# A change to a kernel

A Trainium2 kernel in raw Bass. Each change is traced through the code before it is run; then its result is given, and at the end why.

## The inputs

From the reference program:

~~~python
D_MODEL = 1024
BATCH = 1
SEQ = 1024
DEPTH = 1
GMLP_WIDTH = D_MODEL
GMLP_GROUPS = 8
GMLP_GROUP_DIM = GMLP_WIDTH // GMLP_GROUPS
GMLP_CHUNK = 128
HGRN_HEADS = 8
HGRN_DK = 128
HGRN_DV = D_MODEL // HGRN_HEADS
HGRN_KEY_WIDTH = HGRN_HEADS * HGRN_DK
HGRN_VAL_WIDTH = HGRN_HEADS * HGRN_DV
HGRN_CHUNK = 64
HGRN_SCALE = HGRN_DK ** -0.5
N_BRANCHES = 2
D_FF = -(-(8 * D_MODEL) // (3 * 256)) * 256
IN_SIZES = (GMLP_WIDTH, GMLP_WIDTH, HGRN_KEY_WIDTH, HGRN_KEY_WIDTH,
            HGRN_VAL_WIDTH, HGRN_VAL_WIDTH, D_MODEL, D_MODEL)
IN_WIDTH = sum(IN_SIZES)
NORM_EPS = 1e-6
kernel_name = "gmlp_hgrn2_gated_hybrid_block"
_drawn_inputs = setup_inputs
def setup_inputs(seed: int = 0) -> dict:
    key = jax.random.key(seed)
    ks = jax.random.split(key, 16)
    f32 = jnp.float32
    def normal(k, shape, scale):
        return jax.random.normal(k, shape, f32) * scale
    return {
        "x": normal(ks[0], (BATCH, SEQ, D_MODEL), 1.0),
        "norm_mix_g": 1.0 + normal(ks[1], (DEPTH, D_MODEL), 0.05),
        "w_in": normal(ks[2], (DEPTH, D_MODEL, IN_WIDTH), D_MODEL ** -0.5),
        "gmlp_ln_g": 1.0 + normal(ks[3], (DEPTH, GMLP_WIDTH), 0.05),
        "gmlp_ln_b": normal(ks[4], (DEPTH, GMLP_WIDTH), 0.02),
        "gmlp_w_s": normal(ks[5], (DEPTH, GMLP_GROUPS, GMLP_CHUNK, GMLP_CHUNK), GMLP_CHUNK ** -0.5),
        "gmlp_b_s": 1.0 + normal(ks[6], (DEPTH, GMLP_GROUPS, GMLP_CHUNK), 0.1),
        "hgrn_lb_table": normal(ks[7], (DEPTH + 1, HGRN_KEY_WIDTH), 0.5),
        "hgrn_norm_g": 1.0 + normal(ks[8], (DEPTH, HGRN_DV * HGRN_HEADS), 0.05),
        "w_branch_a": normal(ks[9], (DEPTH, GMLP_WIDTH, D_MODEL), GMLP_WIDTH ** -0.5),
        "w_branch_b": normal(ks[10], (DEPTH, HGRN_VAL_WIDTH, D_MODEL), HGRN_VAL_WIDTH ** -0.5),
        "w_out": normal(ks[11], (DEPTH, D_MODEL, D_MODEL), D_MODEL ** -0.5),
        "norm_ffn_g": 1.0 + normal(ks[12], (DEPTH, D_MODEL), 0.05),
        "w_gate_up": normal(ks[13], (DEPTH, D_MODEL, 2 * D_FF), D_MODEL ** -0.5),
        "w_down": normal(ks[14], (DEPTH, D_FF, D_MODEL), D_FF ** -0.5),
        "norm_final_g": 1.0 + normal(ks[15], (D_MODEL,), 0.05),
    }
def setup_inputs(seed=0):
    import zlib
    import numpy as np
    out = dict(_drawn_inputs(seed))
    spreads = {}
    factors = {'gmlp_ln_g': 4.974,
     'gmlp_ln_b': 24.535,
     'hgrn_norm_g': 3.755,
     'gmlp_b_s': 2.959,
     'norm_ffn_g': 2.784}
    for name, (base, spread) in spreads.items():
        noise = np.random.default_rng([zlib.crc32(name.encode()), seed]).standard_normal(out[name].shape)
        drawn = base * np.exp(spread * noise) if base else spread * noise
        out[name] = __import__('jax').numpy.asarray(drawn.astype(out[name].dtype))
    for name, factor in factors.items():
        out[name] = (out[name] * factor).astype(out[name].dtype)
    return out
~~~

## The kernel

This version passes the check below. Parts that the changes do not touch are left out, as marked.

~~~python
from contextlib import ExitStack
import concourse.bass as bass
from concourse import mybir
F32 = mybir.dt.float32
F32R = mybir.dt.float32r
I32 = mybir.dt.int32
ACT = mybir.ActivationFunctionType
ALU = mybir.AluOpType
P = 128
T = 1024
H = T // 2
D = 1024
KC = D // P
HEADS = 8
CH = 64
NCH = T // CH
NSC = T // P
D_FF = -(-(8 * D) // (3 * 256)) * 256
FC = D_FF // P
EPS = 1e-6
DK_SCALE = float(P) ** -0.5
PARTS = [8, 7, 7]
assert sum(PARTS) == FC
N_HEAD = 0
N_GATE_B = N_HEAD + 4 * HEADS
N_OUT_B = N_GATE_B + KC
N_V = N_OUT_B + KC
N_U = N_V + KC
N_GATE_A = N_U + KC
N_MERGE = N_GATE_A + 2 * KC
N_PART = []
# ... lines 32 to 35 left out
N_BLOCKS = _n
POOL_SQUARES = 3
V_MIX, V_LB0, V_LB1, V_HG, V_LNG, V_LNB, V_FFN, V_FIN = range(8)
def build(nc, x_t, w_stream, vectors, w_spatial, b_spatial, out_t):
    with ExitStack() as ctx:
        def sb(name, shape, dt=F32, stack=ctx):
            return stack.enter_context(nc.sbuf_tensor(name, shape, dt))
        def sem(name):
            return ctx.enter_context(nc.semaphore(name))
# ... lines 45 to 54 left out
        inv_rms = sb("inv_rms", [P, T])
# ... lines 56 to 66 left out
        def alias(name, shape, dt=F32):
            with nc.sbuf_tensor(name, shape, dt) as t:
                return t
# ... lines 70 to 78 left out
            def hb(name, shape=(P, T)):
                return sb(name, list(shape), F32, heads)
# ... lines 81 to 102 left out
        proj = [ctx.enter_context(nc.psum_tensor(f"proj{i}", [P, T], F32)) for i in range(2)]
        ps_a = ctx.enter_context(nc.psum_tensor("ps_a", [P, T], F32))
        ps_b = ctx.enter_context(nc.psum_tensor("ps_b", [P, T], F32))
        w_loaded = [sem(f"w_loaded{i}") for i in range(2)]
        w_hi_ready, w_lo_ready = sem("w_hi_ready"), sem("w_lo_ready")
        proj_done = sem("proj_done")
# ... lines 109 to 128 left out
        qry_ready, dec_ready, dec2_ready = sem("qry_ready"), sem("dec_ready"), sem("dec2_ready")
        exp_mid, exp_out = sem("exp_mid"), sem("exp_out")
        k_mid_ready, q_mid_ready = sem("k_mid_ready"), sem("q_mid_ready")
        k_end_ready, q_cum_ready = sem("k_end_ready"), sem("q_cum_ready")
        k_out_ready, q_sc_ready = sem("k_out_ready"), sem("q_sc_ready")
        i_feat_ready, i_tok_ready, k_tok_ready = sem("i_feat_ready"), sem("i_tok_ready"), sem("k_tok_ready")
        i_turned, k_turned = sem("i_turned"), sem("k_turned")
# ... lines 136 to 160 left out
        def f32(ap):
            return ap.bitcast(F32)
        def chunks(t2d):
            return t2d.rearrange("p (c t) -> p c t", t=CH)
        def later(k):
            return not isinstance(k, int) or k > 0
        def stepped(engine, count, body):
            body(0)
            with engine.Fori(1, count) as k:
                body(k)
        halves = [slice(0, H), slice(H, T)]
        def supers(t2d):
            return t2d.rearrange("p (c t) -> p c t", t=P)
        tail_tokens = [slice(0, H), slice(H, H + H // 2), slice(H + H // 2, T)]
        last_parts = PARTS[-1]
        n_tail = N_PART[-1] + 2 * last_parts
        def tail_weight(c):
            if c < 2:
                return w_hi[c][:, 0:last_parts, :], w_lo[c][:, 0:last_parts, :]
            return tuple(t[:, c - 2, 0:last_parts * P].rearrange("p (k n) -> p k n", n=P) for t in (ffn_hi, h_lo))
        def tail_bank(q, s):
            return proj[q // 2 % 2][:, q % 2 * H:q % 2 * H + (s.stop - s.start)]
        act_before = [sum(PARTS[:i]) for i in range(len(PARTS))]
        @block.sync
# ... lines 185 to 200 left out
        def _(pool):
# ... lines 202 to 220 left out
            nc.gpsimd.affine_select(out=spatial_t[:], in_=spatial_t[:], compare_op=ALU.is_ge, fill=0.0, base=0,
                                    pattern=[[0, KC], [1, P]], channel_multiplier=-1).then_inc(const_ready, 1)
            pool.wait_ge(proj_done, 2 * N_V)
            pool.dma_start(b_bcast[:].rearrange("p g t -> p (g t)"),
                           b_spatial.broadcast_to([P, KC * P])).then_inc(bsp_loaded, 16)
            pool.wait_ge(proj_done, 2 * N_MERGE)
            for c in range(KC):
                pool.dma_start(resid[:, c, :], x_t[:, c, :]).then_inc(x_again[c], 16)
        @block.scalar
        def _(act):
            def split_hi(n, i):
                act.wait_ge(w_loaded[i], 8 * (n - i) + 16)
                if not isinstance(n, int) or n >= 2:
                    act.wait_ge(proj_done, 2 * n - 2)
                nc.scalar.copy(w_hi[i][:], w_raw[i][:]).then_inc(w_hi_ready, 1)
            def rms_guess(s, count):
                act.wait_ge(ve_ready, count)
                nc.scalar.activation(inv_rms[:, s], work[0][:, s], ACT.Abs_reciprocal_sqrt).then_inc(r0_ready, 1)
            act.wait_ge(const_ready, 1)
            nc.scalar.copy(ones_r[:], ones[:]).then_inc(ones_rounded, 1)
            act.wait_ge(vec_loaded, 16)
            for c in range(KC):
                act.wait_ge(x_loaded[c], 16)
                nc.scalar.activation(h_hi[:, c, :], x_in[:, c, :], ACT.Copy,
                                     scale=vecs[:, V_MIX, c:c + 1]).then_inc(h_hi_ready, 1)
                if c == 0:
                    split_hi(0, 0)
                if c == 2:
                    act.wait_ge(lb_step, 3)
                    nc.scalar.activation(lb_tmp[:, 1:3, :], lb_tmp[:, 1:3, :], ACT.Exp).then_inc(lb_exp, 1)
                if c == 3:
                    split_hi(1, 1)
                for q in range(POOL_SQUARES, KC):
                    if c == min(q + 1, KC - 1):
                        nc.scalar.activation(squares[:, q, :], x_in[:, q, :], ACT.Square).then_inc(sq_ready, 1)
            split_hi(2, 0)
            rms_guess(slice(0, T), 1)
            def gate_b(c):
                act.wait_ge(gb_scaled, c + 1)
                nc.scalar.activation(merged[:, c, :], merged[:, c, :], ACT.Sigmoid).then_inc(gate_b_ready, 1)
            def head(h, own=True):
                n = 4 * h
                small = later(h)
                if later(h):
                    split_hi(n + 1, 1)
                if small:
                    split_hi(n + 2, 0)
                if own:
                    act.wait_ge(f_scaled, h + 1)
                    nc.scalar.activation(fgt[:], fgt[:], ACT.Sigmoid).then_inc(sig_ready, 1)
                    act.wait_ge(key_ready, h + 1)
                    nc.scalar.activation(fgt[:], fgt[:], ACT.Ln).then_inc(logf_ready, 1)
                else:
                    gate_b(0)
                if own:
                    act.wait_ge(last_ready, h + 1)
                    if small:
                        act.wait_ge(q_sc_ready, 2 * h)
                    nc.scalar.activation(dec[:], chunks(cum[:])[:, :, CH - 1], ACT.Exp).then_inc(dec_ready, 1)
                    if small:
                        act.wait_ge(diag_done, h)
                    nc.scalar.activation(k_mid[:], fgt[:], ACT.Exp, scale=-1.0).then_inc(exp_mid, 1)
                    nc.scalar.activation(q_mid[:], fgt[:], ACT.Exp).then_inc(exp_mid, 1)
                else:
                    gate_b(1)
                split_hi(n + 3, 1)
                if own:
                    if small:
                        act.wait_ge(cross_done, h)
                        act.wait_ge(k_out_ready, 2 * h)
                    nc.scalar.activation(k_end[:], to_last[:], ACT.Exp).then_inc(exp_out, 1)
                    nc.scalar.activation(q_cum[:], cum[:], ACT.Exp).then_inc(exp_out, 1)
                else:
                    gate_b(2)
                if small:
                    act.wait_ge(o_done, h)
                    if not isinstance(h, int) or h >= 2:
                        act.wait_ge(o_ready, h - 1)
                    nc.scalar.activation(o_sq[:], ps_b[:], ACT.Square).then_inc(osq_ready, 1)
                    act.wait_ge(osq_ready, h)
                    nc.scalar.copy(o_sq_hi[:], o_sq[:]).then_inc(osq_hi_ready, 1)
                split_hi(n + 4, 0)
                if small:
                    act.wait_ge(ove_ready, h)
                    nc.scalar.activation(k_tok[:], o_sq[:], ACT.Abs_reciprocal_sqrt).then_inc(or0_ready, 1)
                if own:
                    act.wait_ge(g_scaled, h + 1)
                    nc.scalar.activation(s_gate[:], s_gate[:], ACT.Silu).then_inc(gate_ready, 1)
                else:
                    gate_b(3)
# ... lines 311 to 314 left out
            act.wait_ge(q_sc_ready, 2 * HEADS)
            head(HEADS, own=False)
            act.wait_ge(o_ready, HEADS)
            for k in range(4):
                split_hi(N_GATE_B + 5 + k, 1 - k % 2)
                for j in range(2):
                    nc.scalar.copy(o_hi[:, 2 * k + j, :], o_raw[:, 2 * k + j, :]).then_inc(o_hi_ready, 1)
                gate_b(4 + k)
            with act.Fori(0, KC // 2) as k:
                for i in range(2):
                    split_hi(2 * k + (N_OUT_B + 1 + i), 1 - i)
            def v_pair(k):
                for i in range(2):
                    split_hi(2 * k + (N_V + 1 + i), 1 - i)
                    act.wait_ge(v_scaled, 2 * k + (i + 1))
                    nc.scalar.activation(work[i][:], work[i][:], ACT.Gelu_apprx_tanh).then_inc(vg_ready, 1)
            stepped(act, KC // 2, v_pair)
            def copy_a(g):
                act.wait_ge(a_raw_ready, g + 1)
                nc.scalar.copy(a_hi[:, g, :], work[1][:]).then_inc(a_hi_ready, 1)
            def u_pair(k):
                for i in range(2):
                    g = 2 * k + i
                    split_hi(g + (N_U + 1), 1 - i)
                    if i or later(k):
                        copy_a(g - 1)
                    else:
                        act.wait_ge(stat_step, 1)
                        nc.scalar.activation(ln_r[:], ln_ve[:], ACT.Abs_reciprocal_sqrt).then_inc(ln_r0_ready, 1)
                    act.wait_ge(u_scaled, g + 1)
                    nc.scalar.activation(work[0][:], work[0][:], ACT.Gelu_apprx_tanh).then_inc(ug_ready, 1)
            stepped(act, KC // 2, u_pair)
            def a_step(j):
                split_hi(2 * j + (N_GATE_A + 1), 1)
                if not later(j):
                    copy_a(KC - 1)
                act.wait_ge(ga_scaled, j + 1)
                nc.scalar.activation(work[2][:], work[2][:], ACT.Sigmoid).then_inc(gate_a_ready, 1)
                split_hi(2 * j + (N_GATE_A + 2), 0)
            stepped(act, KC, a_step)
            for c in range(KC):
                act.wait_ge(m_ready, c + 1)
                nc.scalar.copy(h_hi[:, c, :], merged[:, c, :]).then_inc(m_hi_ready, 1)
            for c in range(KC):
                split_hi(c + (N_MERGE + 1), 1 - c % 2)
                act.wait_ge(x1_ready, c + 1)
                nc.scalar.activation(ffn_hi[:, c, :], resid[:, c, :], ACT.Copy,
                                     scale=vecs[:, V_FFN, c:c + 1]).then_inc(ffn_hi_ready, 1)
                if c:
                    act.wait_ge(ssq_step, c)
                nc.scalar.activation(work[1][:], resid[:, c, :], ACT.Square).then_inc(x1_sq, 1)
            for p, parts in enumerate(PARTS):
                def ff_step(j):
                    n = N_PART[p] + 2 * j
                    k = act_before[p] + j
                    split_hi(n + 1, 1)
                    if p == 0 and not later(j):
                        rms_guess(slice(0, T), 2)
                    act.wait_ge(ff_scaled, k + 1)
                    nc.scalar.activation(work[0][:], work[0][:], ACT.Silu).then_inc(silu_ready, 1)
                    split_hi(n + 2, 0)
                    act.wait_ge(act_raw, k + 1)
                    nc.scalar.copy(act_hi[:, j, :], work[1][:]).then_inc(act_hi_ready, 1)
                stepped(act, parts, ff_step)
                n_down = N_PART[p] + 2 * parts
                if p < len(PARTS) - 1:
                    with act.Fori(0, KC // 2) as k:
                        for i in range(2):
                            split_hi(2 * k + (n_down + 1 + i), 1 - i)
            split_hi(n_tail + 1, 1)
            def tail_hi(c):
                act.wait_ge(w_loaded[c % 2], 8 * (n_tail + c - c % 2) + 16)
                nc.scalar.copy(tail_weight(c)[0], w_raw[c % 2][:, 0:last_parts, :]).then_inc(w_hi_ready, 1)
            for c in range(2, 6):
                tail_hi(c)
            act.wait_ge(act_lo_ready, FC)
            for part, s in enumerate(tail_tokens):
                for c in range(KC):
                    q = KC * part + c
                    act.wait_ge(down_ready, KC * (len(PARTS) - 1) + q + 1)
                    if c:
                        act.wait_ge(ssq_step, KC + (KC - 1) * part + c)
                    nc.scalar.activation(work[1][:, s], resid[:, c, s], ACT.Square).then_inc(x1_sq, 1)
                    if q < 2:
                        tail_hi(6 + q)
                    if part and c == 1:
                        rms_guess(tail_tokens[part - 1], 2 + part)
            rms_guess(tail_tokens[-1], 2 + len(tail_tokens))
        @block.vector
        def _(dve):
            def split_lo(n, i):
                dve.wait_ge(w_hi_ready, n + 1)
                if not isinstance(n, int) or n >= 2:
                    dve.wait_ge(proj_done, 2 * n - 2)
                nc.vector.tensor_tensor(w_lo[i][:], w_raw[i][:], f32(w_hi[i][:]), ALU.subtract
                                        ).then_inc(w_lo_ready, 1)
            def inverse_rms(s, count, between=None):
                dve.wait_ge(ssq_done, count)
                nc.vector.tensor_scalar(work[0][:, s], ps_a[:, s], 1.0 / D, EPS, ALU.mult, ALU.add
                                        ).then_inc(ve_ready, 1)
                if between is not None:
                    between()
                dve.wait_ge(r0_ready, count)
                nc.vector.tensor_tensor(work[2][:, s], inv_rms[:, s], inv_rms[:, s], ALU.mult).then_inc(newton, 1)
                dve.wait_ge(newton, 2 * count - 1)
                nc.vector.scalar_tensor_tensor(out=work[2][:, s], in0=work[0][:, s], scalar=-0.5, in1=work[2][:, s],
                                               op0=ALU.mult, op1=ALU.mult).then_inc(newton, 1)
                dve.wait_ge(newton, 2 * count)
                nc.vector.scalar_tensor_tensor(out=inv_rms[:, s], in0=work[2][:, s], scalar=1.5, in1=inv_rms[:, s],
                                               op0=ALU.add, op1=ALU.mult).then_inc(rms_ready, 1)
                dve.wait_ge(rms_ready, count)
            def times_inv_rms(out, i, scaled):
                scale_tile(out, proj[i], scaled)
            def scale_tile(out, ps, scaled):
                nc.vector.tensor_tensor(out, ps[:], inv_rms[:], ALU.mult).then_inc(scaled, 1)
            nc.vector.memset(keep[:], 1.0).then_inc(lb_step, 1)
            nc.vector.memset(scores[:], 0.0).then_inc(lb_step, 1)
# ... lines 432 to 438 left out
            def add_squares(c):
                dve.wait_ge(sq_ready, c - POOL_SQUARES + 1)
                if c > POOL_SQUARES + 1:
                    dve.wait_ge(ssq_first, c - POOL_SQUARES - 1)
                nc.vector.tensor_tensor(squares[:, POOL_SQUARES, :], squares[:, POOL_SQUARES, :],
                                        squares[:, c, :], ALU.add).then_inc(ssq_first, 1)
            for c in range(KC):
                dve.wait_ge(h_hi_ready, c + 1)
                nc.vector.scalar_tensor_tensor(out=h_lo[:, c, :], in0=x_in[:, c, :], scalar=vecs[:, V_MIX, c:c + 1],
                                               in1=f32(h_hi[:, c, :]), op0=ALU.mult, op1=ALU.subtract
                                               ).then_inc(h_lo_ready, 1)
                if c == 0:
                    split_lo(0, 0)
                if c == 3:
                    split_lo(1, 1)
                if c - 1 > POOL_SQUARES + 1:
                    add_squares(c - 2)
            add_squares(KC - 2)
            add_squares(KC - 1)
            dve.wait_ge(sq_pool, 2 * POOL_SQUARES - 1)
            dve.wait_ge(ssq_first, KC - POOL_SQUARES - 1)
            nc.vector.tensor_tensor(squares[:, 0, :], squares[:, 0, :], squares[:, POOL_SQUARES, :], ALU.add
                                    ).then_inc(ssq_first, 1)
            dve.wait_ge(lb_exp, 2)
            nc.vector.tensor_tensor(lb_tmp[:, 3, :], lb_tmp[:, 1, :], lb_tmp[:, 2, :], ALU.add).then_inc(lb_step, 1)
            dve.wait_ge(lb_step, 4)
            nc.vector.reciprocal(lb_tmp[:, 3, :], lb_tmp[:, 3, :]).then_inc(lb_step, 1)
            dve.wait_ge(lb_step, 5)
            nc.vector.tensor_tensor(lb[:], lb_tmp[:, 1, :], lb_tmp[:, 3, :], ALU.mult).then_inc(lb_step, 1)
            dve.wait_ge(lb_step, 6)
            nc.vector.tensor_scalar(one_minus_lb[:], lb[:], -1.0, 1.0, ALU.mult, ALU.add).then_inc(lb_step, 1)
            dve.wait_ge(lb_step, 7)
            inverse_rms(slice(0, T), 1, between=lambda: split_lo(2, 0))
            def head(h, own=True):
                n = 4 * h
                small = later(h)
                if small:
                    split_lo(n + 1, 1)
                if small:
                    dve.wait_ge(i_turned, h)
                    if not isinstance(h, int) or h >= 2:
                        dve.wait_ge(o_ready, h - 1)
                    nc.vector.tensor_copy(i_tok[:], ps_a[:]).then_inc(i_tok_ready, 1)
                dve.wait_ge(proj_done, 2 * n + 2)
                if own:
                    if small:
                        dve.wait_ge(exp_mid, 2 * h)
                    times_inv_rms(fgt[:], 0, f_scaled)
                else:
                    times_inv_rms(merged[:, 0, :], 0, gb_scaled)
                if small:
                    split_lo(n + 2, 0)
                    dve.wait_ge(k_turned, h)
                    nc.vector.tensor_copy(k_tok[:, 0:T - P], ps_b[:, 0:T - P]).then_inc(k_tok_ready, 1)
                if own:
                    dve.wait_ge(sig_ready, h + 1)
                    nc.vector.tensor_scalar(fgt[:], fgt[:], one_minus_lb[:, bass.ds(h, 1)], lb[:, bass.ds(h, 1)], ALU.mult, ALU.add
                                            ).then_inc(f_ready, 1)
                    dve.wait_ge(f_ready, h + 1)
                    nc.vector.tensor_scalar(key[:], fgt[:], -1.0, 1.0, ALU.mult, ALU.add).then_inc(key_ready, 1)
                if own:
                    dve.wait_ge(logf_ready, h + 1)
                    if small:
                        dve.wait_ge(exp_out, 2 * h)
                    nc.vector.tensor_tensor_scan(cum[:], keep[:], fgt[:], 0.0, ALU.mult, ALU.add
                                                 ).then_inc(cum_ready, 1)
                    dve.wait_ge(cum_ready, h + 1)
                    nc.vector.tensor_tensor(chunks(fgt[:]), chunks(cum[:]),
                                            chunks(cum[:])[:, :, CH // 2 - 1:CH // 2].broadcast_to([P, NCH, CH]),
                                            ALU.subtract).then_inc(mid_ready, 1)
                    nc.vector.tensor_tensor(chunks(to_last[:]),
                                            chunks(cum[:])[:, :, CH - 1:CH].broadcast_to([P, NCH, CH]),
                                            chunks(cum[:]), ALU.subtract).then_inc(last_ready, 1)
                if small:
                    dve.wait_ge(ds_done, h)
                    if not isinstance(h, int) or h >= 2:
                        dve.wait_ge(o_done, h - 1)
                    ds = supers(ps_a[:])
                    nc.vector.tensor_copy(state[:, 0, :], ds[:, 0, :]).then_inc(state_step, 1)
                    for c in range(1, NSC - 1):
                        dve.wait_ge(state_step, (NSC - 1) * (h - 1) + c)
                        nc.vector.scalar_tensor_tensor(out=state[:, c, :], in0=state[:, c - 1, :],
                                                       scalar=dec2[:, c:c + 1], in1=ds[:, c, :],
                                                       op0=ALU.mult, op1=ALU.add).then_inc(state_step, 1)
                dve.wait_ge(proj_done, 2 * n + 4)
                if own:
                    if small:
                        dve.wait_ge(q_cum_ready, h)
                    nc.vector.scalar_tensor_tensor(out=qry[:], in0=proj[1][:], scalar=DK_SCALE, in1=inv_rms[:],
                                                   op0=ALU.mult, op1=ALU.mult).then_inc(qry_ready, 1)
                else:
                    times_inv_rms(merged[:, 1, :], 1, gb_scaled)
                if small:
                    dve.wait_ge(const_ready, 3)
                    dve.wait_ge(diag_done, h)
                    nc.vector.copy_predicated(scores[:], causal[:].bitcast(I32)[:, None, :].broadcast_to([P, NSC, P]),
                                              supers(ps_b[:])).then_inc(diag_ready, 1)
                split_lo(n + 3, 1)
                if own:
                    dve.wait_ge(exp_mid, 2 * h + 1)
                    nc.vector.tensor_tensor(k_mid[:], k_mid[:], key[:], ALU.mult).then_inc(k_mid_ready, 1)
                    dve.wait_ge(exp_mid, 2 * h + 2)
                    dve.wait_ge(qry_ready, h + 1)
                    nc.vector.tensor_tensor(q_mid[:], q_mid[:], qry[:], ALU.mult).then_inc(q_mid_ready, 1)
                if small:
                    dve.wait_ge(cross_done, h)
                    dve.wait_ge(diag_ready, h)
                    nc.vector.tensor_copy(scores[0:CH, :, CH:P],
                                          ps_a[0:CH, 0:H].rearrange("p (c t) -> p c t", t=CH)
                                          ).then_inc(cross_ready, 1)
                dve.wait_ge(proj_done, 2 * n + 6)
                if own:
                    if small:
                        dve.wait_ge(i_turned, h)
                    scale_tile(i_feat[:], proj[0] if small else ps_b, i_feat_ready)
                else:
                    times_inv_rms(merged[:, 2, :], 0, gb_scaled)
                if small:
                    dve.wait_ge(osq_hi_ready, h)
                    nc.vector.tensor_tensor(o_sq_lo[:], o_sq[:], f32(o_sq_hi[:]), ALU.subtract
                                            ).then_inc(osq_lo_ready, 1)
                split_lo(n + 4, 0)
                if own:
                    dve.wait_ge(exp_out, 2 * h + 1)
                    nc.vector.tensor_tensor(k_end[:], k_end[:], key[:], ALU.mult).then_inc(k_end_ready, 1)
                    dve.wait_ge(exp_out, 2 * h + 2)
                    nc.vector.tensor_tensor(q_cum[:], q_cum[:], qry[:], ALU.mult).then_inc(q_cum_ready, 1)
                    dve.wait_ge(dec_ready, h + 1)
                    d = dec[:].rearrange("p (c two) -> p c two", two=2)
# ... lines 568 to 577 left out
                    if small:
                        dve.wait_ge(o_done, h)
                    dve.wait_ge(q_cum_ready, h + 1)
                    nc.vector.tensor_tensor(qs[:, :, 1, :], qc[:, :, 1, :],
                                            d[:, :, 0:1].broadcast_to([P, NSC, CH]), ALU.mult).then_inc(q_sc_ready, 1)
                    nc.vector.tensor_tensor(dec2[:], d[:, :, 0], d[:, :, 1], ALU.mult).then_inc(dec2_ready, 1)
                    nc.vector.tensor_copy(qs[:, :, 0, :], qc[:, :, 0, :]).then_inc(q_sc_ready, 1)
                if small:
# ... lines 586 to 601 left out
                    nc.vector.tensor_tensor(o_raw[:, h - 1, :], o_raw[:, h - 1, :], k_tok[:], ALU.mult
                                            ).then_inc(o_ready, 1)
                dve.wait_ge(proj_done, 2 * n + 8)
                if own:
                    times_inv_rms(s_gate[:], 1, g_scaled)
                else:
# ... lines 608 to 610 left out
            with dve.Fori(2, HEADS) as h:
                head(h)
            head(HEADS, own=False)
            with dve.Fori(0, 2) as k:
                for i in range(2):
                    split_lo(2 * k + (N_GATE_B + 5 + i), 1 - i)
                    for j in range(2):
                        c = 4 * k + (2 * i + j)
                        dve.wait_ge(o_hi_ready, c + 1)
                        nc.vector.tensor_tensor(o_lo[:, c, :], o_raw[:, c, :], f32(o_hi[:, c, :]), ALU.subtract
                                                ).then_inc(o_lo_ready, 1)
                    dve.wait_ge(proj_done, 4 * k + (2 * (N_GATE_B + 4 + i) + 2))
                    times_inv_rms(merged[:, 2 * k + (4 + i), :], i, gb_scaled)
            with dve.Fori(0, KC // 2) as k:
                for i in range(2):
                    split_lo(2 * k + (N_OUT_B + 1 + i), 1 - i)
                    dve.wait_ge(proj_done, 4 * k + (2 * (N_OUT_B + i) + 2))
                    dve.wait_ge(gate_b_ready, 2 * k + (i + 1))
                    nc.vector.tensor_tensor(merged[:, 2 * k + i, :], proj[i][:], merged[:, 2 * k + i, :], ALU.mult
                                            ).then_inc(part_ready, 1)
            v_rows = v_tok[:]
            def take_v(j, ps):
                dve.wait_ge(v_turned, j + 1)
                nc.vector.tensor_copy(v_rows[:, j, :, :], supers(ps[:])).then_inc(v_tok_ready, 1)
            def group_stats(part):
                dve.wait_ge(v_tok_ready, 4 * part + 4)
                for t in range(NSC):
                    nc.vector.bn_stats(stats[:, t, part, :], v_rows[:, 4 * part:4 * part + 4, t, :]
                                       ).then_inc(bn_step, 1)
            def v_pair(k):
                for i in range(2):
                    split_lo(2 * k + (N_V + 1 + i), 1 - i)
                    if i or later(k):
                        take_v(2 * k + (i - 1), [ps_b, ps_a][i])
                    else:
                        dve.wait_ge(rowsum_done, 1)
                        dve.wait_ge(bsp_loaded, 16)
                        for g in range(KC):
                            nc.vector.scalar_tensor_tensor(out=mix_bias[:, g, :], in0=supers(ps_b[:])[:, g, :],
                                                           scalar=vecs[:, V_LNB, g:g + 1], in1=b_bcast[:, g, :],
                                                           op0=ALU.mult, op1=ALU.add).then_inc(bias_ready, 1)
                    if isinstance(k, int) and k == KC // 2 - 1 and i == 0:
                        group_stats(0)
                    if later(k):
                        dve.wait_ge(v_turned, 2 * k + (i - 1))
                    dve.wait_ge(proj_done, 4 * k + (2 * (N_V + i) + 2))
                    times_inv_rms(work[i][:], i, v_scaled)
            stepped(dve, KC // 2 - 1, v_pair)
# ... lines 659 to 692 left out
            def u_pair(k):
                for i in range(2):
                    g = 2 * k + i
                    split_lo(g + (N_U + 1), 1 - i)
                    if i or later(k):
                        mix(g - 1, [ps_b, ps_a][i])
                    else:
# ... lines 700 to 704 left out
                    nc.vector.tensor_tensor(supers(work[2][:]), supers(work[2][:]),
                                            ln_r[:, :, None].broadcast_to([P, NSC, P]), ALU.mult
                                            ).then_inc(z_ready, 1)
                    dve.wait_ge(proj_done, 2 * g + (2 * N_U + 2))
                    if not (i or later(k)):
                        dve.wait_ge(v_turned, KC)
                    times_inv_rms(work[0][:], i, u_scaled)
            stepped(dve, KC // 2, u_pair)
            def a_step(j):
                split_lo(2 * j + (N_GATE_A + 1), 1)
                if not later(j):
                    mix(KC - 1, ps_b)
                dve.wait_ge(proj_done, 4 * j + (2 * N_GATE_A + 2))
                times_inv_rms(work[2][:], 0, ga_scaled)
                split_lo(2 * j + (N_GATE_A + 2), 0)
                if isinstance(j, int) and j == KC - 1:
                    for c in range(KC - 1):
                        merged_low(c)
                dve.wait_ge(proj_done, 4 * j + (2 * N_GATE_A + 4))
                dve.wait_ge(gate_a_ready, j + 1)
                nc.vector.tensor_tensor(work[0][:], proj[1][:], work[2][:], ALU.mult).then_inc(ya_ready, 1)
                dve.wait_ge(ya_ready, j + 1)
                nc.vector.tensor_tensor(merged[:, j, :], merged[:, j, :], work[0][:], ALU.add).then_inc(m_ready, 1)
            def merged_low(c):
                dve.wait_ge(m_hi_ready, c + 1)
                nc.vector.tensor_tensor(merged_lo[:, c, :], merged[:, c, :], f32(h_hi[:, c, :]), ALU.subtract
                                        ).then_inc(m_lo_ready, 1)
            stepped(dve, KC - 1, a_step)
            a_step(KC - 1)
            merged_low(KC - 1)
            for c in range(KC):
                split_lo(N_MERGE + 1 + c, 1 - c % 2)
                dve.wait_ge(proj_done, 2 * (N_MERGE + c) + 2)
                dve.wait_ge(x_again[c], 16)
                nc.vector.tensor_tensor(resid[:, c, :], proj[c % 2][:], resid[:, c, :], ALU.add).then_inc(x1_ready, 1)
                dve.wait_ge(ffn_hi_ready, c + 1)
                nc.vector.scalar_tensor_tensor(out=h_lo[:, c, :], in0=resid[:, c, :], scalar=vecs[:, V_FFN, c:c + 1],
                                               in1=f32(ffn_hi[:, c, :]), op0=ALU.mult, op1=ALU.subtract
                                               ).then_inc(ffn_lo_ready, 1)
                dve.wait_ge(x1_sq, c + 1)
                if c:
                    dve.wait_ge(ssq_step, c)
                    nc.vector.tensor_tensor(work[0][:], work[0][:], work[1][:], ALU.add).then_inc(ssq_step, 1)
                else:
                    nc.vector.tensor_copy(work[0][:], work[1][:]).then_inc(ssq_step, 1)
            for p, parts in enumerate(PARTS):
                def ff_step(j):
                    n = N_PART[p] + 2 * j
                    k = act_before[p] + j
                    split_lo(n + 1, 1)
                    if p == 0 and not later(j):
                        inverse_rms(slice(0, T), 2)
                    dve.wait_ge(proj_done, 2 * n + 2)
                    times_inv_rms(work[0][:], 0, ff_scaled)
                    split_lo(n + 2, 0)
                    dve.wait_ge(silu_ready, k + 1)
                    nc.vector.tensor_tensor(work[0][:], work[0][:], inv_rms[:], ALU.mult).then_inc(silu_scaled, 1)
                    dve.wait_ge(silu_scaled, k + 1)
                    dve.wait_ge(proj_done, 2 * n + 4)
                    nc.vector.tensor_tensor(work[1][:], proj[1][:], work[0][:], ALU.mult).then_inc(act_raw, 1)
                    dve.wait_ge(act_hi_ready, k + 1)
                    nc.vector.tensor_tensor(act_lo[:, j, :], work[1][:], f32(act_hi[:, j, :]), ALU.subtract
                                            ).then_inc(act_lo_ready, 1)
                stepped(dve, parts, ff_step)
                n_down = N_PART[p] + 2 * parts
                if p < len(PARTS) - 1:
                    with dve.Fori(0, KC // 2) as k:
                        for i in range(2):
                            split_lo(2 * k + (n_down + 1 + i), 1 - i)
                            dve.wait_ge(proj_done, 4 * k + (2 * (n_down + i) + 2))
                            nc.vector.tensor_tensor(resid[:, 2 * k + i, :], proj[i][:], resid[:, 2 * k + i, :], ALU.add
                                                    ).then_inc(down_ready, 1)
            def tail_lo(c):
                dve.wait_ge(w_hi_ready, n_tail + c + 1)
                hi, lo = tail_weight(c)
                nc.vector.tensor_tensor(lo, w_raw[c % 2][:, 0:last_parts, :], f32(hi), ALU.subtract
                                        ).then_inc(w_lo_ready, 1)
            def store_ready(s, c):
                nc.vector.scalar_tensor_tensor(out=resid[:, c, s], in0=resid[:, c, s],
                                               scalar=vecs[:, V_FIN, c:c + 1], in1=inv_rms[:, s],
                                               op0=ALU.mult, op1=ALU.mult).then_inc(out_ready, 1)
            split_lo(n_tail + 1, 1)
            for c in range(2, 4):
                tail_lo(c)
            for part, s in enumerate(tail_tokens):
                for c in range(KC):
                    q = KC * part + c
                    dve.wait_ge(tail_done, q + 1)
                    nc.vector.tensor_tensor(resid[:, c, s], tail_bank(q, s), resid[:, c, s], ALU.add
                                            ).then_inc(down_ready, 1)
                    if part == 0 and c + 4 < KC:
                        tail_lo(c + 4)
                    if c < KC - 1:
# ... lines 798 to 802 left out
                        else:
                            nc.vector.tensor_copy(work[0][:, s], work[1][:, s]).then_inc(ssq_step, 1)
                    if part and c == 1:
                        inverse_rms(tail_tokens[part - 1], 2 + part)
                    if part and 2 <= c < 6:
                        for cc in (2 * c - 4, 2 * c - 3):
                            store_ready(tail_tokens[part - 1], cc)
            inverse_rms(tail_tokens[-1], 2 + len(tail_tokens))
            for c in range(KC):
                store_ready(tail_tokens[-1], c)
        @block.tensor
        def _(pe):
            def products(out, hi, lo, i, k, s, last_k=KC - 1):
                nc.tensor.matmul(out[:, s], w_hi[i][:, k, :], hi[:, k, s], start=(k == 0), stop=False)
                nc.tensor.matmul(out[:, s], w_hi[i][:, k, :], lo[:, k, s], start=False, stop=False)
                return nc.tensor.matmul(out[:, s], w_lo[i][:, k, :], hi[:, k, s], start=False, stop=(k == last_k))
            def wait_block(n, free=None):
                pe.wait_ge(w_hi_ready, n + 1)
                pe.wait_ge(w_lo_ready, n + 1)
                if free is not None:
                    pe.wait_ge(*free)
            def half_block(n, i, half, hi, lo, free=None, chunks_in=KC, between=None, out=None):
                if half == 0:
                    wait_block(n, free)
                for k in range(chunks_in):
                    if between is not None and k == between[0]:
                        between[1]()
                    last = products(out or proj[i], hi, lo, i, k, halves[half], chunks_in - 1)
                last.then_inc(proj_done, 1)
            def full_block(n, i, hi, lo, free=None, chunks_in=KC, wait_chunk=None):
                if wait_chunk is None:
                    half_block(n, i, 0, hi, lo, free=free, chunks_in=chunks_in)
                    half_block(n, i, 1, hi, lo, chunks_in=chunks_in)
                else:
                    wait_block(n, free)
                    for k in range(chunks_in):
                        wait_chunk(k)
                        for s in halves:
                            last = products(proj[i], hi, lo, i, k, s, chunks_in - 1)
                            if k == chunks_in - 1:
                                last.then_inc(proj_done, 1)
            def first_blocks():
                lead = KC // 2
# ... lines 846 to 849 left out
                for i, k in order:
                    if i == 0:
                        pe.wait_ge(h_hi_ready, k + 1)
                        pe.wait_ge(h_lo_ready, k + 1)
                    elif k == 0:
                        wait_block(1)
                    if (i, k) == (0, KC - 1):
                        pe.wait_ge(const_ready, 1)
                        sum_squares(squares[:, 0, :], ssq_first, KC - POOL_SQUARES)
                    for s in halves:
                        last = products(proj[i], h_hi, h_lo, i, k, s)
                        if k == KC - 1:
                            last.then_inc(proj_done, 1)
            def tail_squares(part):
                s = tail_tokens[part]
                pe.wait_ge(ssq_step, KC + (KC - 1) * (part + 1))
                nc.tensor.matmul(ps_a[:, s], ones[:], work[0][:, s], start=True, stop=False)
                pe.wait_ge(x1_sq, KC + KC * (part + 1))
                nc.tensor.matmul(ps_a[:, s], ones[:], work[1][:, s], start=False, stop=True).then_inc(ssq_done, 1)
            def sum_squares(tile, ready, count):
                pe.wait_ge(ready, count)
                for s in halves:
                    last = nc.tensor.matmul(ps_a[:, s], ones[:], tile[:, s], start=True, stop=True)
                last.then_inc(ssq_done, 1)
            def head(h, own=True):
                n = 4 * h
                small = later(h)
                first = isinstance(h, int) and h == 0
                def slot(b, half):
                    if own:
                        free = [(i_feat_ready, h), (g_scaled, h), (f_scaled, h + 1), (qry_ready, h + 1)][b]
                    else:
                        free = [(i_feat_ready, HEADS), (g_scaled, HEADS), (gb_scaled, 1), (gb_scaled, 2)][b]
                    if first and b < 2:
                        if b == half == 0:
                            first_blocks()
                    elif first and b == 2:
                        half_block(n + b, 0, half, h_hi, h_lo, out=ps_b)
                    else:
                        half_block(n + b, b % 2, half, h_hi, h_lo, free=free)
# ... lines 890 to 922 left out
                if small:
                    pe.wait_ge(state_step, (NSC - 1) * h)
                    pe.wait_ge(k_end_ready, h)
                    pe.wait_ge(q_cum_ready, h)
                    for c in range(NSC):
                        last = nc.tensor.matmul(ps_a[0:CH, CH * c:CH * c + CH], chunks(k_end[:])[:, 2 * c, :],
# ... lines 929 to 959 left out
            def yb_pair(k):
                for i in range(2):
                    def wait_o(c):
                        pe.wait_ge(o_hi_ready, c + 1)
                        pe.wait_ge(o_lo_ready, c + 1)
                    full_block(2 * k + (N_OUT_B + i), i, o_hi, o_lo,
                               free=(part_ready, 2 * k + (i - 1)) if later(k) else (gb_scaled, KC - 1 + i),
                               wait_chunk=None if later(k) or i else wait_o)
            stepped(pe, KC // 2, yb_pair)
            def turn_v(j, i):
                pe.wait_ge(vg_ready, j + 1)
                if later(j):
                    pe.wait_ge(v_tok_ready, j)
                ps = [ps_a, ps_b][i]
                for c in range(NSC):
                    last = nc.tensor.transpose(supers(ps[:])[:, c, :], supers(work[i][:])[:, c, :], ident[:])
                last.then_inc(v_turned, 1)
# ... lines 977 to 992 left out
            def mixing(g, i):
                pe.wait_ge(z_ready, g + 1)
                if later(g):
                    pe.wait_ge(mix_ready, g)
                else:
                    pe.wait_ge(v_tok_ready, KC - 1)
                ps = [ps_a, ps_b][i]
                for c in range(NSC):
                    rhs = spatial_t[:, g, :]
                    last = nc.tensor.matmul(supers(ps[:])[:, c, :], supers(work[2][:])[:, c, :], rhs,
                                            start=True, stop=True)
                last.then_inc(mixed_done, 1)
            def u_pair(k):
                for i in range(2):
                    n = 2 * k + (N_U + i)
                    free = (u_scaled, 2 * k + (i - 1)) if later(k) else (v_scaled, KC - 1 + i)
                    half_block(n, i, 0, h_hi, h_lo, free=free,
                               between=None if i or later(k) else (4, lambda: turn_v(KC - 1, 1)))
                    if i or later(k):
                        mixing(2 * k + (i - 1), 1 - i)
                    half_block(n, i, 1, h_hi, h_lo)
            stepped(pe, KC // 2, u_pair)
            def a_step(j):
                n = 2 * j + N_GATE_A
                half_block(n, 0, 0, h_hi, h_lo, free=(ga_scaled, j) if later(j) else (u_scaled, KC - 1))
                if not later(j):
                    mixing(KC - 1, 1)
                half_block(n, 0, 1, h_hi, h_lo)
                def wait_a(c):
                    pe.wait_ge(a_hi_ready, c + 1)
                    pe.wait_ge(a_lo_ready, c + 1)
                full_block(n + 1, 1, a_hi, a_lo, free=(ya_ready, j) if later(j) else (u_scaled, KC),
                           wait_chunk=None if later(j) else wait_a)
            stepped(pe, KC, a_step)
            def out_pair(k):
                for i in range(2):
                    def wait_m(c):
                        pe.wait_ge(m_hi_ready, c + 1)
                        pe.wait_ge(m_lo_ready, c + 1)
                    if later(k):
                        free = (x1_ready, 2 * k + (i - 1))
                    else:
                        free = [(ga_scaled, KC), (ya_ready, KC)][i]
                    full_block(2 * k + (N_MERGE + i), i, h_hi, merged_lo, free=free,
                               wait_chunk=None if later(k) or i else wait_m)
            stepped(pe, KC // 2, out_pair)
            def wait_ffn(c):
                pe.wait_ge(ffn_hi_ready, c + 1)
                pe.wait_ge(ffn_lo_ready, c + 1)
            for p, parts in enumerate(PARTS):
# ... lines 1043 to 1062 left out
                def wait_act(c):
                    pe.wait_ge(act_hi_ready, act_before[p] + c + 1)
                    pe.wait_ge(act_lo_ready, act_before[p] + c + 1)
                def down_pair(k):
                    for i in range(2):
                        if later(k):
                            free = (down_ready, 2 * k + (KC * p + i - 1))
                        else:
                            free = [(ff_scaled, done), (act_raw, done)][i]
                        full_block(2 * k + (n_down + i), i, act_hi, act_lo, free=free, chunks_in=parts,
                                   wait_chunk=None if later(k) or i else wait_act)
                stepped(pe, KC // 2, down_pair)
            for part, s in enumerate(tail_tokens):
# ... lines 1076 to 1100 left out
def kernel(x, norm_mix_g, w_in, gmlp_ln_g, gmlp_ln_b, gmlp_w_s, gmlp_b_s, hgrn_lb_table, hgrn_norm_g,
# ... lines 1102 to 1105 left out
    def blocks(w):
        w = np.asarray(w)
        return w.reshape(w.shape[0] // P, P, w.shape[1] // P, P).transpose(2, 1, 0, 3)
# ... lines 1109 to 1144 left out
    args = [nc.dram_tensor(name, a.shape, F32, kind="ExternalInput").ap() for name, a in arrays.items()]
    out_t = nc.dram_tensor("out_t", (P, KC, T), F32, kind="ExternalOutput").ap()
# ... lines 1147 to 1151 left out
~~~

## The check

Each version is built for the chip and then run in the instruction-level simulator with its race detector on. The run must end, and the outputs must be finite and agree with the reference within bounds. A version can fail by a data race, a semaphore race, a deadlock, NaN or inf, wrong values, a read of memory that it has not written, or a refusal by the build. The simulator fills memory that was never written with NaN and refuses most reads of bytes that still belong to an earlier tile.

## Change 1, to the kernel above

~~~diff
--- before.py
+++ after.py
@@ -255,6 +255,7 @@
                         nc.scalar.activation(squares[:, q, :], x_in[:, q, :], ACT.Square).then_inc(sq_ready, 1)
             split_hi(2, 0)
             rms_guess(slice(0, T), 1)
+            split_hi(3, 1)
             def gate_b(c):
                 act.wait_ge(gb_scaled, c + 1)
                 nc.scalar.activation(merged[:, c, :], merged[:, c, :], ACT.Sigmoid).then_inc(gate_b_ready, 1)
@@ -283,7 +284,8 @@
                     nc.scalar.activation(q_mid[:], fgt[:], ACT.Exp).then_inc(exp_mid, 1)
                 else:
                     gate_b(1)
-                split_hi(n + 3, 1)
+                if small:
+                    split_hi(n + 3, 1)
                 if own:
                     if small:
                         act.wait_ge(cross_done, h)
@@ -469,6 +471,10 @@
             nc.vector.tensor_scalar(one_minus_lb[:], lb[:], -1.0, 1.0, ALU.mult, ALU.add).then_inc(lb_step, 1)
             dve.wait_ge(lb_step, 7)
             inverse_rms(slice(0, T), 1, between=lambda: split_lo(2, 0))
+            def take_query(h):
+                dve.wait_ge(proj_done, 8 * h + 4)
+                nc.vector.scalar_tensor_tensor(out=qry[:], in0=proj[1][:], scalar=DK_SCALE, in1=inv_rms[:],
+                                               op0=ALU.mult, op1=ALU.mult).then_inc(qry_ready, 1)
             def head(h, own=True):
                 n = 4 * h
                 small = later(h)
@@ -488,6 +494,9 @@
                     times_inv_rms(merged[:, 0, :], 0, gb_scaled)
                 if small:
                     split_lo(n + 2, 0)
+                else:
+                    take_query(h)
+                    split_lo(n + 3, 1)
                     dve.wait_ge(k_turned, h)
                     nc.vector.tensor_copy(k_tok[:, 0:T - P], ps_b[:, 0:T - P]).then_inc(k_tok_ready, 1)
                 if own:
@@ -520,20 +529,19 @@
                         nc.vector.scalar_tensor_tensor(out=state[:, c, :], in0=state[:, c - 1, :],
                                                        scalar=dec2[:, c:c + 1], in1=ds[:, c, :],
                                                        op0=ALU.mult, op1=ALU.add).then_inc(state_step, 1)
-                dve.wait_ge(proj_done, 2 * n + 4)
-                if own:
-                    if small:
-                        dve.wait_ge(q_cum_ready, h)
-                    nc.vector.scalar_tensor_tensor(out=qry[:], in0=proj[1][:], scalar=DK_SCALE, in1=inv_rms[:],
-                                                   op0=ALU.mult, op1=ALU.mult).then_inc(qry_ready, 1)
-                else:
+                if own and small:
+                    dve.wait_ge(q_cum_ready, h)
+                    take_query(h)
+                elif not own:
+                    dve.wait_ge(proj_done, 2 * n + 4)
                     times_inv_rms(merged[:, 1, :], 1, gb_scaled)
                 if small:
                     dve.wait_ge(const_ready, 3)
                     dve.wait_ge(diag_done, h)
                     nc.vector.copy_predicated(scores[:], causal[:].bitcast(I32)[:, None, :].broadcast_to([P, NSC, P]),
                                               supers(ps_b[:])).then_inc(diag_ready, 1)
-                split_lo(n + 3, 1)
+                if small:
+                    split_lo(n + 3, 1)
                 if own:
                     dve.wait_ge(exp_mid, 2 * h + 1)
                     nc.vector.tensor_tensor(k_mid[:], k_mid[:], key[:], ALU.mult).then_inc(k_mid_ready, 1)
~~~

### Trace

1. The diff, hunk by hunk.
 - ACT, before `head`: a new `split_hi(3, 1)` after `rms_guess(slice(0, T), 1)`. It touches `w_raw[1]`, `w_hi[1]`, `w_loaded[1]`, `proj_done` and `w_hi_ready`.
 - ACT `head`: `split_hi(n + 3, 1)` runs only under `if small:`.
 - DVE: a new helper `take_query(h)`. It waits on `proj_done`, reads `proj[1]` and `inv_rms`, writes `qry`, and increments `qry_ready`.
 - DVE `head`, first part: an `else:` with `take_query(h)` and `split_lo(n + 3, 1)` is inserted between `split_lo(n + 2, 0)` and the two `k_tok` lines. It touches `w_lo[1]`, `ps_b`, `k_tok`, `k_turned` and `k_tok_ready`.
 - DVE `head`, middle: the query scaling becomes `if own and small: ... take_query(h)`, with `elif not own` for `merged[:, 1, :]`. The later `split_lo(n + 3, 1)` runs only under `if small:`.

2. ACT order of weight splits. Before the head the calls are n = 0, 1, 2 and now 3. In `head(0)`, `later(0)` is false, so n+1, n+2 and n+3 are skipped, and n+4 = 4 follows. In `head(1)`, small holds, giving 5, 6, 7, 8. The sequence has no gap or repeat, so `w_hi_ready` still counts n+1 for block n.

3. Does `split_hi(3, 1)` overwrite `w_hi[1]` too early? It waits `w_loaded[1] >= 8 * 2 + 16 = 32` and `proj_done >= 4`. Block 1 is the last user of `w_hi[1]`, and 4 increments mean blocks 0 and 1 are complete. TensorE matmuls complete in program order, per the Trainium skill's TensorE page. The reader `split_lo(1, 1)` precedes block 1 through `w_lo_ready`. This closes at the `proj_done` wait.

4. Can that wait block ACT for ever? The wait needs blocks 0 and 1 only. Block 1 needs `w_hi_ready >= 2` and `w_lo_ready >= 2`, both supplied earlier. The body of `first_blocks` is partly left out, but its printed waits are on `h_hi_ready`, `h_lo_ready`, `const_ready` and `ssq_first`, none of which depends on ACT after `split_hi(2, 0)`. The wait closes.

5. `take_query(h)` count. The old wait was `2 * n + 4` with n = 4h, that is 8h + 4. The new wait `8 * h + 4` gives 4 for h = 0, 12 for h = 1 and 60 for h = 7. These are equal. The operands are one PSUM tensor input, one SBUF input and an SBUF output, as before.

6. `take_query(0)` place. DVE has already executed `dve.wait_ge(rms_ready, count)` in `inverse_rms`, so `inv_rms` is visible. `proj[1]` holds block 1 under `proj_done >= 4`. `qry` has no earlier reader at h = 0. Releasing `qry_ready` to 1 earlier lets PE begin block 3 into `proj[1]`, which is correct because the read is complete. This move closes.

7. `split_lo(3, 1)` at h = 0 waits `w_hi_ready >= 4`, met by step 2, and `proj_done >= 4`. The following split is `split_lo(4, 0)`, so `w_lo_ready` also keeps its order 0, 1, 2, 3, 4.

8. The lines that follow the inserted `else:`. After the patch the text reads:
 `if small:` / `split_lo(n + 2, 0)` / `else:` / `take_query(h)` / `split_lo(n + 3, 1)` / `dve.wait_ge(k_turned, h)` / `nc.vector.tensor_copy(k_tok[:, 0:T - P], ps_b[:, 0:T - P]).then_inc(k_tok_ready, 1)`.
 The two `k_tok` lines keep the indentation of the branch above them, so they now belong to `else:`. Earlier they ran for h >= 1. They now run only when small is false, at h = 0.

9. Trip h = 0. Is the copy harmless there? `dve.wait_ge(k_turned, 0)` passes at once, so it orders nothing. The copy reads `ps_b[:, 0:896]`: columns 0 to 511 in the tensor's first bank and 512 to 895 in its second. Who writes `ps_b` in this period? PE `slot` has `elif first and b == 2: half_block(n + b, 0, half, h_hi, h_lo, out=ps_b)`, so block 2 accumulates straight into `ps_b`.

10. Is block 2 ordered with the copy in either direction? Block 2 starts on `wait_block(2)`, meaning `w_hi_ready >= 3` and `w_lo_ready >= 3`, with `free` None. The third `w_lo_ready` comes from `between=lambda: split_lo(2, 0)` inside `inverse_rms`, well before the copy. So PE need not wait for the copy. Its completion gives `proj_done` 6. DVE before the copy has waited only for `proj_done` 4, through `take_query(0)` and `split_lo(3, 1)`; its wait for 6 stands later, at `dve.wait_ge(proj_done, 2 * n + 6)`. `split_lo(3, 1)` also waits for ACT's split 3, which needs only 4. No printed edge orders the two. Some of PE's `head` is left out, but an unseen PE wait would have to name a semaphore raised by this copy or one after it to close this direction.

11. Do they overlap in time? After `split_lo(2, 0)` DVE performs three Newton operations, the `fgt` scaling, the query and split 3. Each spans 1024 columns, at about 1.1 us or more per fp32 operation from the Vector page's formula. That is around 7 us. Block 2 needs 24 matmuls of 512 columns per half, about 5 us per half when warm and full-rate. The copy therefore likely falls while PE is within block 2, probably in the second half. The Trainium skill's PSUM page says a TensorE write and a VectorE read on one bank and quadrant at once is a collision. Even without exact overlap, the accesses are unordered.

12. Could the read meet never-written bytes instead? If PE has not passed the first chunk of half 1, columns 512 to 895 have not been written by this kernel. That depends on timing. The race with writes of half 0 exists in either case.

13. Trips h >= 1. `k_tok_ready` receives one increment in all, at h = 0. The PE waits on it lie in left-out lines, so their counts are not assumed. From printed code, the turned key held in `ps_b` for head h - 1 is never copied into `k_tok` for any h >= 1. `k_tok` is next written by ACT's `Abs_reciprocal_sqrt` for the norm. Later failure is therefore either stalled waits or wrong state products. Both come after the h = 0 copy.

14. Middle hunk, for completeness. At h = 1 `dve.wait_ge(q_cum_ready, 1)` precedes `take_query(1)`, keeping the old guard on `qry`. For `own=False`, the wait is `2 * 32 + 4 = 68` and `merged[:, 1, :]` is written as before. `split_lo(n + 3, 1)` runs because `later(HEADS)` is true. All close.

15. Weighing. The weight and query reordering is sound. The fault is the `k_tok` copy captured by `else:`. The first thing met is its unguarded read of `ps_b` at h = 0 against block 2's matmul writes, unordered by any printed wait. Next in rank is a NaN or unwritten read on the same instruction, possible only if PE lags. A stall in a later head, from `k_tok_ready` stopping at 1, comes after. The forecast is a data race on `ps_b`.

Verdict before the run: it fails with a data race (chance of passing: 2 in 100).

### Result

The version failed with a data race.

~~~text
PsumBankConflict: PSUM bank conflict (core 0): DVE READ(ps_b) and the earlier PE WRITE(ps_b) both use PSUM bank 6, partitions 0-31, and nothing orders them: the earlier instruction is PE instruction #122 and engine DVE is only synchronized with PE instructions through #98.
Prior Instruction I-2751 :  PE Matmult out=[dt.float32@ps_b_set:[[1024, 128], [1, 512]]] in=[dt.float32r@h_hi_set+7168:[[8192, 128], [1, 512]], dt.float32r@w_lo0_set+896:[[1024, 128], [1, 128]]] start_tensor_calc=False stop_tensor_calc=True tile_size=(128, 128) tile_position=(0, 0)  update:S[proj_done]++1
Current Instruction I-1113 : DVE TensorCopy wait:S[k_turned]>=0 out=[dt.float32@k_tok_set:[[1024, 128], [1, 896]]] in=[dt.float32@ps_b_set:[[1024, 128], [1, 896]]]  update:S[k_tok_ready]++1
~~~

## Trying a fix

Steps 8 to 10 found this: the copy captured by `else:` reads `ps_b` behind `k_turned>=0`, while PE #122, closing half 0 of block 2, is beyond the #98 DVE has synchronized with. The copy must return to the `small` branch, after `split_lo(n + 2, 0)`.

~~~diff
--- before.py
+++ after.py
@@ -495,9 +495,9 @@
                 if small:
                     split_lo(n + 2, 0)
+                    dve.wait_ge(k_turned, h)
+                    nc.vector.tensor_copy(k_tok[:, 0:T - P], ps_b[:, 0:T - P]).then_inc(k_tok_ready, 1)
                 else:
                     take_query(h)
                     split_lo(n + 3, 1)
-                    dve.wait_ge(k_turned, h)
-                    nc.vector.tensor_copy(k_tok[:, 0:T - P], ps_b[:, 0:T - P]).then_inc(k_tok_ready, 1)
                 if own:
                     dve.wait_ge(sig_ready, h + 1)
~~~

The copy leaves trip 0 and runs once in each trip from h = 1, behind a real `k_turned` count, so `k_tok_ready` counts as in the passing kernel. The early query and split 3 stay, both behind `proj_done` 4 and with weight splits still in order. The remaining risk is a left-out weight load or PE wait that stalls the early split or races with it; that is small. Chance of passing: 93 in 100.

The patched version passed the check.

The run confirms that the `k_tok` copy, back in the `small` branch, no longer meets block 2; the version was not run on a chip. The patch cures the fault and adds no wait. It gives up nothing of the change: the query scaling and split 3 stay early at h = 0. No run tested those hunks alone, so none is proven by itself. The left-out loads and PE waits of which the forecast warned brought no stall or race in this run.

## Why change 1 failed

The deciding rule is the check's, and the Trainium skill's PSUM page gives its ground: two engines on one PSUM bank and the same 32-partition quadrant need an order between them. Before the change `if small:` gave it, by keeping the copy out of the trip in which block 2 goes into `ps_b`; from h = 1 the copy had a real `k_turned` count.

A chip could be harmed. By that page, a TensorE write and a VectorE read that meet on one bank and quadrant raise an error, and the read mostly gets wrong data; whether they meet in time was not run.

The trace in hindsight. The forecast before the first run was right, and steps 8 to 10 decided it. Step 11's overlap "probably in the second half" rests on estimated durations; the message reports missing order, not timing. Step 12's unwritten read did not come first, and whether it could occur was not run. Step 13's missing copy for h >= 1 rests on printed code, though its stall depends on left-out PE waits; the patched version has the copy again. Step 4 leaned on the partly left-out `first_blocks`; in the patched version that wait blocked nothing.

To carry over. When an `else:` is inserted in the middle of an `if` body, reread the unchanged lines below it: they change branch without appearing as edits, and a wait on a loop index may become a wait for 0.
